# Vector-engine schedule of the RWKV chunk phase: the removal product and the beta scaling are redistributed over the gaps of the inverse levels

A Trainium2 kernel in raw Bass, reviewed for correctness before it was run.

## The reference

~~~python
import numpy as np
import jax
import jax.numpy as jnp
from jax import lax
D_MODEL = 1024
BATCH = 1
SEQ = 2048
DEPTH = 1
GRID_W = 64
CTX_LEN = 256
RET_HEAD_DIM = 128
RET_WIDTH = D_MODEL // 2
RET_HEADS = RET_WIDTH // RET_HEAD_DIM
RET_CHUNK = 128
RET_EPS = 1e-5
ROPE_BASE = 10000.0
RWKV_HEAD_DIM = 64
RWKV_WIDTH = D_MODEL // 2
RWKV_HEADS = RWKV_WIDTH // RWKV_HEAD_DIM
DECAY_LORA = 64
ICLR_LORA = 64
GATE_LORA = 128
RWKV_EPS = 64e-5
N_EXPERTS = 16
EXPERT_FF = 1024
CAPACITY_FACTOR = 2
N_MOD = 6
NORM_EPS = 1e-6
STATE_SIZES = (RET_WIDTH, RET_WIDTH, RWKV_WIDTH, RWKV_WIDTH, DECAY_LORA, ICLR_LORA)
QUERY_SIZES = (RET_WIDTH, RET_WIDTH, RWKV_WIDTH, GATE_LORA, 2 * D_MODEL)
STATE_COLS = sum(STATE_SIZES)
IN_COLS = STATE_COLS + sum(QUERY_SIZES)
SHIFT_STATE_COLS = 2 * RWKV_WIDTH + DECAY_LORA + ICLR_LORA
SHIFT_QUERY_COLS = RWKV_WIDTH + GATE_LORA
SHIFT_COLS = SHIFT_STATE_COLS + SHIFT_QUERY_COLS
kernel_name = 'hybrid_retention_rwkv7_ecmoe_dit_layer'
def _split(z, sizes):
    offs = np.cumsum((0,) + tuple(sizes))
    return [z[..., int(offs[i]):int(offs[i + 1])] for i in range(len(sizes))]
def _ident(a):
    return a
def _flip(a):
    return a[:, ::-1]
def _heads(a, dim):
    return a.reshape(a.shape[:-1] + (a.shape[-1] // dim, dim))
def _rmsnorm(x, g):
    xf = x.astype(jnp.float32)
    y = xf * lax.rsqrt(jnp.mean(xf * xf, axis=-1, keepdims=True) + NORM_EPS)
    return (y * g.astype(jnp.float32)).astype(x.dtype)
def _head_norm(x, eps):
    xf = x.astype(jnp.float32)
    mu = jnp.mean(xf, axis=-1, keepdims=True)
    var = jnp.mean(jnp.square(xf - mu), axis=-1, keepdims=True)
    y = (xf - mu) * lax.rsqrt(var + eps)
    return y.reshape(y.shape[:-2] + (-1,))
def _rope_2d(x):
    n = x.shape[1]
    t = jnp.arange(n)
    half = x.shape[-1] // 2
    nfreq = half // 2
    inv = ROPE_BASE ** (-jnp.arange(nfreq, dtype=jnp.float32) / nfreq)
    ang = jnp.concatenate([(t // GRID_W).astype(jnp.float32)[:, None] * inv,
                           (t % GRID_W).astype(jnp.float32)[:, None] * inv], axis=-1)
    cos = jnp.cos(ang)[None, :, None, :].astype(x.dtype)
    sin = jnp.sin(ang)[None, :, None, :].astype(x.dtype)
    x1, x2 = x[..., :half], x[..., half:]
    return jnp.concatenate([x1 * cos - x2 * sin, x1 * sin + x2 * cos], axis=-1)
def _centred_shift(p, mu):
    prev = jnp.pad(p[:, :-1], ((0, 0), (1, 0), (0, 0)))
    nxt = jnp.pad(p[:, 1:], ((0, 0), (0, 1), (0, 0)))
    return p + mu[0] * (prev - p) + mu[1] * (nxt - p)
def _retention_chunkwise(q, k, v, log_gamma, r0):
    b, t, h, _ = q.shape
    dv = v.shape[-1]
    n_chunks = t // RET_CHUNK
    lg = log_gamma.astype(jnp.float32)
    pos = jnp.arange(RET_CHUNK, dtype=jnp.float32)
    diff = pos[:, None] - pos[None, :]
    intra = jnp.where(diff >= 0, jnp.exp(lg[:, None, None] * jnp.maximum(diff, 0.0)), 0.0)
    cross = jnp.exp(lg[None, :] * (pos[:, None] + 1.0))
    tail = jnp.exp(lg[None, :] * (RET_CHUNK - 1.0 - pos[:, None]))
    chunk_decay = jnp.exp(lg * RET_CHUNK)
    def to_chunks(a):
        a = a.astype(jnp.float32).reshape(b, n_chunks, RET_CHUNK, h, a.shape[-1])
        return jnp.moveaxis(a, 1, 0)
    def step(r, xs):
        qc, kc, vc = xs
        s = jnp.einsum('bihd,bjhd->bhij', qc, kc) * intra
        o = (jnp.einsum('bhij,bjhe->bihe', s, vc)
             + jnp.einsum('bihd,bhde->bihe', qc, r) * cross[None, :, :, None])
        r = r * chunk_decay[None, :, None, None] + jnp.einsum('bjhd,bjhe->bhde', kc * tail[None, :, :, None], vc)
        return r, o
    r_final, o = lax.scan(step, r0.astype(jnp.float32), (to_chunks(q), to_chunks(k), to_chunks(v)))
    o = jnp.moveaxis(o, 0, 1).reshape(b, t, h, dv)
    return o.astype(v.dtype), r_final
def _retention_final_state(k, v, log_gamma):
    t = k.shape[1]
    w = jnp.exp(log_gamma[None, :] * (t - 1.0 - jnp.arange(t, dtype=jnp.float32)[:, None]))
    return jnp.einsum('bjhd,bjhe->bhde', k.astype(jnp.float32) * w[None, :, :, None], v.astype(jnp.float32))
def _rwkv7_scan(s0, w, k, v, kk, a, r=None):
    seq = [w, k, v, kk, a] + ([] if r is None else [r])
    xs = tuple(jnp.moveaxis(t.astype(jnp.float32), 1, 0) for t in seq)
    def step(s, xt):
        wt, kt, vt, kkt, at = xt[:5]
        sa = jnp.einsum('bhvk,bhk->bhv', s, -kkt)
        s = (s * wt[:, :, None, :] + sa[..., None] * (kkt * at)[:, :, None, :]
             + vt[..., None] * kt[:, :, None, :])
        if r is None:
            return s, None
        return s, jnp.einsum('bhvk,bhk->bhv', s, xt[5])
    s, ys = lax.scan(step, s0, xs)
    if r is None:
        return s, None
    return s, jnp.moveaxis(ys, 0, 1).astype(v.dtype)
def _side_state(h, lp, latent):
    z = h @ lp['w_in'][:, :STATE_COLS]
    ret_k, ret_v = _split(z[..., :2 * RET_WIDTH], (RET_WIDTH, RET_WIDTH))
    zr = _centred_shift(z[..., 2 * RET_WIDTH:], lp['rwkv_mu'][:, :SHIFT_STATE_COLS])
    k, v, wd, ad = _split(zr, (RWKV_WIDTH, RWKV_WIDTH, DECAY_LORA, ICLR_LORA))
    ret_k = _heads(ret_k, RET_HEAD_DIM) * (RET_HEAD_DIM ** -0.5)
    if latent:
        ret_k = _rope_2d(ret_k)
    kk = _heads(k * lp['rwkv_k_k'], RWKV_HEAD_DIM).astype(jnp.float32)
    kk = kk * lax.rsqrt(jnp.sum(kk * kk, axis=-1, keepdims=True) + 1e-12)
    u = lp['rwkv_w0'][:, None, None, :] + jnp.einsum('btr,drc->dbtc', jnp.tanh(wd), lp['rwkv_w2'])
    w = jnp.exp(-jnp.exp(-jax.nn.softplus(-u.astype(jnp.float32)) - 0.5))
    a = jax.nn.sigmoid(lp['rwkv_a0'][:, None, None, :] + jnp.einsum('btr,drc->dbtc', ad, lp['rwkv_a2']))
    k_dir = k[None] * (1.0 + (a - 1.0) * lp['rwkv_k_a'])
    return {'ret_k': ret_k, 'ret_v': _heads(ret_v, RET_HEAD_DIM), 'kk': kk,
            'w': _heads(w, RWKV_HEAD_DIM), 'a': _heads(a, RWKV_HEAD_DIM),
            'k': _heads(k_dir, RWKV_HEAD_DIM), 'v': _heads(v, RWKV_HEAD_DIM)}
def _side_query(h, lp, latent):
    z = h @ lp['w_in'][:, STATE_COLS:]
    ret_q, ret_g = _split(z[..., :2 * RET_WIDTH], (RET_WIDTH, RET_WIDTH))
    zr = _centred_shift(z[..., 2 * RET_WIDTH:2 * RET_WIDTH + SHIFT_QUERY_COLS], lp['rwkv_mu'][:, SHIFT_STATE_COLS:])
    r, gd = _split(zr, (RWKV_WIDTH, GATE_LORA))
    merge = z[..., 2 * RET_WIDTH + SHIFT_QUERY_COLS:]
    ret_q = _heads(ret_q, RET_HEAD_DIM)
    if latent:
        ret_q = _rope_2d(ret_q)
    return {'ret_q': ret_q, 'ret_g': ret_g, 'r': _heads(r, RWKV_HEAD_DIM),
            'rwkv_g': jax.nn.sigmoid(gd) @ lp['rwkv_g2'], 'merge': jax.nn.sigmoid(merge)}
def _branch_merge(ret_o, rwkv_o, st, qu, lp):
    dt = qu['ret_g'].dtype
    y_ret = (jax.nn.silu(qu['ret_g']) * (_head_norm(ret_o, RET_EPS) * lp['ret_gn_g']).astype(dt)) @ lp['w_br_ret']
    r_k = lp['rwkv_r_k'].reshape(RWKV_HEADS, RWKV_HEAD_DIM)
    bonus = jnp.sum(qu['r'][None] * st['k'] * r_k, axis=-1, keepdims=True).sum(0) * st['v']
    y_rw = (_head_norm(rwkv_o, RWKV_EPS) * lp['rwkv_ln_g'] + lp['rwkv_ln_b']).astype(dt)
    y_rw = ((y_rw + bonus.reshape(bonus.shape[:-2] + (-1,))) * qu['rwkv_g']) @ lp['w_br_rwkv']
    g_ret, g_rw = jnp.split(qu['merge'], 2, axis=-1)
    return (g_ret * y_ret + g_rw * y_rw) @ lp['w_out']
def _token_mixer(h_lat, h_ctx, lp, ctx_out):
    st_l = _side_state(h_lat, lp, True)
    qu_l = _side_query(h_lat, lp, True)
    st_c = _side_state(h_ctx, lp, False)
    qu_c = _side_query(h_ctx, lp, False) if ctx_out else None
    log_gamma = -jnp.exp(lp['ret_log_decay'].astype(jnp.float32))
    b = h_lat.shape[0]
    zero_ret = jnp.zeros((b, RET_HEADS, RET_HEAD_DIM, RET_HEAD_DIM), jnp.float32)
    zero_rw = jnp.zeros((b, RWKV_HEADS, RWKV_HEAD_DIM, RWKV_HEAD_DIM), jnp.float32)
    ret_l, rw_l, ret_c, rw_c = [], [], [], []
    for d, f in enumerate((_ident, _flip)):
        if ctx_out:
            o, r_state = _retention_chunkwise(f(qu_c['ret_q']), f(st_c['ret_k']), f(st_c['ret_v']), log_gamma[d], zero_ret)
            ret_c.append(f(o))
        else:
            r_state = _retention_final_state(f(st_c['ret_k']), f(st_c['ret_v']), log_gamma[d])
        o, _ = _retention_chunkwise(f(qu_l['ret_q']), f(st_l['ret_k']), f(st_l['ret_v']), log_gamma[d], r_state)
        ret_l.append(f(o))
        s_state, o = _rwkv7_scan(zero_rw, f(st_c['w'][d]), f(st_c['k'][d]), f(st_c['v']), f(st_c['kk']),
                                 f(st_c['a'][d]), f(qu_c['r']) if ctx_out else None)
        if ctx_out:
            rw_c.append(f(o))
        _, o = _rwkv7_scan(s_state, f(st_l['w'][d]), f(st_l['k'][d]), f(st_l['v']), f(st_l['kk']),
                           f(st_l['a'][d]), f(qu_l['r']))
        rw_l.append(f(o))
    y_lat = _branch_merge(ret_l[0] + ret_l[1], rw_l[0] + rw_l[1], st_l, qu_l, lp)
    y_ctx = _branch_merge(ret_c[0] + ret_c[1], rw_c[0] + rw_c[1], st_c, qu_c, lp) if ctx_out else None
    return y_lat, y_ctx
def _expert_choice_ffn(h, w_router, w_gate, w_up, w_down):
    b, n, d = h.shape
    cap = CAPACITY_FACTOR * n // N_EXPERTS
    aff = jax.nn.softmax((h @ w_router).astype(jnp.float32), axis=-1)
    gate, idx = lax.top_k(jnp.swapaxes(aff, 1, 2), cap)
    xg = jax.vmap(lambda hb, ib: hb[ib])(h, idx)
    hid = jax.nn.silu(jnp.einsum('becd,edf->becf', xg, w_gate)) * jnp.einsum('becd,edf->becf', xg, w_up)
    out = jnp.einsum('becf,efd->becd', hid, w_down) * gate[..., None].astype(h.dtype)
    return jax.vmap(lambda ob, ib: jnp.zeros((n, d), ob.dtype).at[ib.reshape(-1)].add(ob.reshape(-1, d)))(out, idx)
def setup_inputs(seed: int = 0) -> dict:
    key = jax.random.key(seed)
    ks = iter(jax.random.split(key, 32))
    f32 = jnp.float32
    def nrm(shape, scale):
        return scale * jax.random.normal(next(ks), shape, f32)
    L, D = DEPTH, D_MODEL
    ret_init = jnp.log(-jnp.log1p(-(2.0 ** (-5.0 - jnp.arange(RET_HEADS, dtype=f32)))))
    return {
        'x': nrm((BATCH, SEQ, D), 1.0),
        'c': nrm((BATCH, D), 1.0),
        'ctx': nrm((BATCH, CTX_LEN, D), 1.0),
        'c_ctx': nrm((D,), 1.0),
        'w_mod': nrm((L, D, N_MOD * D), 0.5 * D ** -0.5),
        'b_mod': nrm((L, N_MOD * D), 0.02),
        'norm_g': 1.0 + nrm((L, 4, D), 0.05),
        'w_in': nrm((L, D, IN_COLS), D ** -0.5),
        'ret_log_decay': ret_init[None, None, :] + nrm((L, 2, RET_HEADS), 0.1),
        'ret_gn_g': 1.0 + nrm((L, RET_WIDTH), 0.05),
        'rwkv_mu': jax.random.uniform(next(ks), (L, 2, SHIFT_COLS), f32, 0.0, 0.5),
        'rwkv_k_k': 0.85 + nrm((L, RWKV_WIDTH), 0.05),
        'rwkv_k_a': 1.0 + nrm((L, RWKV_WIDTH), 0.05),
        'rwkv_r_k': nrm((L, RWKV_WIDTH), 0.1),
        'rwkv_w0': jax.random.uniform(next(ks), (L, 2, RWKV_WIDTH), f32, -6.0, 0.0),
        'rwkv_w2': nrm((L, 2, DECAY_LORA, RWKV_WIDTH), 0.5 * DECAY_LORA ** -0.5),
        'rwkv_a0': nrm((L, 2, RWKV_WIDTH), 0.1),
        'rwkv_a2': nrm((L, 2, ICLR_LORA, RWKV_WIDTH), ICLR_LORA ** -0.5),
        'rwkv_g2': nrm((L, GATE_LORA, RWKV_WIDTH), GATE_LORA ** -0.5),
        'rwkv_ln_g': 1.0 + nrm((L, RWKV_WIDTH), 0.05),
        'rwkv_ln_b': nrm((L, RWKV_WIDTH), 0.02),
        'w_br_ret': nrm((L, RET_WIDTH, D), RET_WIDTH ** -0.5),
        'w_br_rwkv': nrm((L, RWKV_WIDTH, D), RWKV_WIDTH ** -0.5),
        'w_out': nrm((L, D, D), D ** -0.5),
        'w_router': nrm((L, D, N_EXPERTS), D ** -0.5),
        'w_gate': nrm((L, N_EXPERTS, D, EXPERT_FF), D ** -0.5),
        'w_up': nrm((L, N_EXPERTS, D, EXPERT_FF), D ** -0.5),
        'w_down': nrm((L, N_EXPERTS, EXPERT_FF, D), EXPERT_FF ** -0.5),
    }
def reference(x, c, ctx, c_ctx, w_mod, b_mod, norm_g, w_in, ret_log_decay, ret_gn_g, rwkv_mu,
              rwkv_k_k, rwkv_k_a, rwkv_r_k, rwkv_w0, rwkv_w2, rwkv_a0, rwkv_a2, rwkv_g2,
              rwkv_ln_g, rwkv_ln_b, w_br_ret, w_br_rwkv, w_out, w_router, w_gate, w_up, w_down):
    for l in range(DEPTH):
        last = l == DEPTH - 1
        lp = {'w_in': w_in[l], 'ret_log_decay': ret_log_decay[l], 'ret_gn_g': ret_gn_g[l],
              'rwkv_mu': rwkv_mu[l], 'rwkv_k_k': rwkv_k_k[l], 'rwkv_k_a': rwkv_k_a[l], 'rwkv_r_k': rwkv_r_k[l],
              'rwkv_w0': rwkv_w0[l], 'rwkv_w2': rwkv_w2[l], 'rwkv_a0': rwkv_a0[l], 'rwkv_a2': rwkv_a2[l],
              'rwkv_g2': rwkv_g2[l], 'rwkv_ln_g': rwkv_ln_g[l], 'rwkv_ln_b': rwkv_ln_b[l],
              'w_br_ret': w_br_ret[l], 'w_br_rwkv': w_br_rwkv[l], 'w_out': w_out[l]}
        ng = norm_g[l]
        sh1, sc1, g1, sh2, sc2, g2 = jnp.split((jax.nn.silu(c) @ w_mod[l] + b_mod[l])[:, None, :], N_MOD, axis=-1)
        csh1, csc1, cg1, csh2, csc2, cg2 = jnp.split(jax.nn.silu(c_ctx) @ w_mod[l] + b_mod[l], N_MOD, axis=-1)
        h_lat = _rmsnorm(x, ng[0]) * (1.0 + sc1) + sh1
        h_ctx = _rmsnorm(ctx, ng[0]) * (1.0 + csc1) + csh1
        y_lat, y_ctx = _token_mixer(h_lat, h_ctx, lp, not last)
        x = x + g1 * _rmsnorm(y_lat, ng[1])
        h2 = _rmsnorm(x, ng[2]) * (1.0 + sc2) + sh2
        x = x + g2 * _rmsnorm(_expert_choice_ffn(h2, w_router[l], w_gate[l], w_up[l], w_down[l]), ng[3])
        if not last:
            ctx = ctx + cg1 * _rmsnorm(y_ctx, ng[1])
            hc2 = _rmsnorm(ctx, ng[2]) * (1.0 + csc2) + csh2
            ctx = ctx + cg2 * _rmsnorm(_expert_choice_ffn(hc2, w_router[l], w_gate[l], w_up[l], w_down[l]), ng[3])
    return x
_drawn_inputs = setup_inputs
def setup_inputs(seed=0):
    import zlib
    import numpy as np
    out = dict(_drawn_inputs(seed))
    spreads = {}
    factors = {'rwkv_ln_b': 7.867, 'rwkv_a0': 3.592, 'rwkv_w2': 2.667}
    for name, (base, spread) in spreads.items():
        noise = np.random.default_rng([zlib.crc32(name.encode()), seed]).standard_normal(out[name].shape)
        drawn = base * np.exp(spread * noise) if base else spread * noise
        out[name] = jnp.asarray(drawn.astype(out[name].dtype))
    for name, factor in factors.items():
        out[name] = (out[name] * factor).astype(out[name].dtype)
    return out
~~~

## The kernel before

This version passed the check below.

Parts that the change does not touch are left out, as marked.

~~~python
from contextlib import ExitStack
import numpy as np
import concourse.bass as bass
from concourse import mybir
F32 = mybir.dt.float32
F32R = mybir.dt.float32r
BF16 = mybir.dt.bfloat16
I32 = mybir.dt.int32
U32 = mybir.dt.uint32
ALU = mybir.AluOpType
ACT = mybir.ActivationFunctionType
AX = mybir.AxisListType
P = 128
D = 1024
KT = D // P
CTX, LAT = 256, 2048
TOK = CTX + LAT
NT = TOK // P
CT = CTX // P
RH, RD = 4, 128
WH, WD = 8, 64
HALF = 512
NE, CAP, FF = 16, 256, 1024
MOD = 6 * D
XW = D + NE
EPS = 1e-6
RET_EPS, RWKV_EPS = 1e-5, 64e-5
DEC = float(np.exp(-0.5))
ds = bass.ds
Z_RK, Z_RV, Z_K, Z_V, Z_WA, Z_GD, Z_RQ, Z_R, Z_RG, Z_MG = 0, 4, 8, 12, 16, 17, 18, 22, 26, 30
NZ = 46
START = 0
class Room:
# ... lines 34 to 47 left out
    def sb(self, name, shape, dt=F32):
        return self.stack.enter_context(self.nc.sbuf_tensor(f"{self.tag}__{name}", list(shape), dt))
    def ps(self, name, shape, dt=F32):
        return self.stack.enter_context(self.nc.psum_tensor(f"{self.tag}__{name}", list(shape), dt))
    def sem(self, name, start=None):
        self.sems.append((self.nc.alloc_semaphore(f"{self.tag}__{name}"), self.start if start is None else start))
# ... lines 54 to 75 left out
def projection(nc, T):
    EARLY = 2 * D // 256
    with Room(nc, "prj") as room:
# ... lines 79 to 93 left out
        early = {n: nc.alloc_semaphore(f"prj__{n}") for n in (
            "zeroed", "const_in", "rows_in", "silu_ok", "turn_ok", "cond_ok", "made", "moved", "added", "mod_ok")}
        early["wm_in"] = [nc.alloc_semaphore(f"prj__wm_in{g}") for g in range(EARLY)]
        project(nc, T, ident, pick, rowmod, scale, biasT, cond, (w, w_in), (xin, x_in), (ones, g2, mu, par, chan_in), (small, gain, early))
def rwkv_chunks(nc, T, hold):
    C, HC, NG, GH, LEV, B = P, 64, 2, 4, 5, 4
    SLABS = 2 * NT
    LAST = SLABS - 1
    with Room(nc, "rwc") as room:
# ... lines 103 to 117 left out
        aS = [sb(f"aS{d}", [P, C]) for d in range(2)]
        sg, L, D, D2, e_bk, e_rho, e_al, av, kd, bb, bon = [sb(n, [P, 4, C]) for n in (
            "sg", "L", "D", "D2", "e_bk", "e_rho", "e_al", "av", "kd", "bb", "bon")]
        AR = [sb(f"AR{u}", [P, 4, 2, C]) for u in range(B)]
        beta, kappa = [sb(n, [P, 4, C]) for n in ("beta", "kappa")]
        BK = [sb(f"BK{u}", [P, WH, 4, HC]) for u in range(B)]
        beta_t, kappa_t, v_t = [[sb(f"{n}{u}", [P, HALF]) for u in range(B)] for n in ("beta_t", "kappa_t", "v_t")]
# ... lines 125 to 129 left out
        H = [sb(f"H{d}", [P, 4, WD]) for d in range(2)]
        Hb = [sb(f"Hb{d}", [P, 4, WD]) for d in range(2)]
        fl = sb("fl", [P, 2, 4])
        F = [sb(f"F{u}", [P, 2, 4, WD]) for u in range(B)]
        dl = [sb(f"dl{d}", [P, 4]) for d in range(2)]
        bo = sb("bo", [P, C])
        XB, TP = [[room.ps(f"{n}{g}", [P, 512]) for g in range(NG)] for n in ("XB", "TP")]
        TTP, EB = [room.ps(n, [P, 512]) for n in ("TTP", "EB")]
        PB = [room.ps(f"PB{t}", [P, 512]) for t in range(2)]
        MB, RB = (XB, TP), (EB, PB[0])
# ... lines 140 to 149 left out
        N = dict(um=1, am=1, m1=2, trm=3, bonm=1, t0m=2, xm=2 * LEV, tm=2 * LEV, ttm=LEV, em=2, gm=6, vm0=1, vm1=1, rhm0=1, rhm1=1, uum0=1, uum1=1, ym0=1, ym1=1, sm0=1, sm1=1,
# ... lines 151 to 154 left out
        S = {n: sem(n) for n in N}
        y_out, b_out = [sem(f"y_out{t}") for t in range(2)], sem("b_out")
        block = room.block()
        NLD = 8
        NCONST = 9
        def at(name, j, k=None):
            return N[name] * j + (N[name] if k is None else k) + START
        def slab_at(j):
            i, d = j // 2, j % 2
            return i * C if d == 0 else (NT + 1 - i) % NT * C
        @block.sync
        def _(sp):
# ... lines 167 to 173 left out
            def load(j):
# ... lines 175 to 181 left out
                for n in names:
                    rows = T[n][:, ds(c, C)].rearrange("(q p) t -> p q t", p=P)
                    if n != "vS":
                        sp.dma_start(ld[d][n][:, :, :], rows).then_inc(lds[d], 16)
                        continue
                    sp.dma_start(ld[d][n][0:HC, :, :], rows[0:HC, :, :]).then_inc(lds[d], 16)
                    for s in range(2):
                        sp.dma_start(ld[d][n][HC:P, :, side(s)], rows[HC:P, :, side(1 - s)]).then_inc(lds[d], 16)
            def store_bonus(j):
                sp.wait_ge(S["bonc"], at("bonc", j))
# ... lines 192 to 292 left out
        def _(act):
# ... lines 294 to 306 left out
            def scale_bk(j):
                x1, s1, x2, s2 = scales(j)
                act.wait_ge(S["dd2"], at("dd2", j))
                if j:
                    act.wait_ge(S["kappad"], at("kappad", j - 1))
                act.activation(e_bk[:, :, :], x1[:, :, :], ACT.Exp, scale=s1).then_inc(S["ebk"], 1)
            def scale_al(j):
                x1, s1, x2, s2 = scales(j)
# ... lines 315 to 356 left out
            def solved(j, t):
                act.wait_ge(S[f"uum{t}"], at(f"uum{t}", j))
                cp(U[t][:, :], PB[t][:, 0:256], f"uc{t}")
            def outputs(j, t):
                act.wait_ge(S[f"ym{t}"], at(f"ym{t}", j))
                if j:
                    act.wait_ge(y_out[t], 32 * j + START)
                cp(yo[t][:, :], PB[t][:, 256:512], f"yc{t}")
            def inverses(j):
                for g in range(NG):
                    act.wait_ge(S["tm"], at("tm", j, 2 * LEV - 1 + g))
                    if j:
                        act.wait_ge(S["em"], at("em", j - 1, g + 1))
                        act.wait_ge(S["imt"], at("imt", j - 1, g + 1))
                    cp(T32[:, g, :, :], h4(TP[g]), "t32")
                act.wait_ge(S["ttm"], at("ttm", j))
                if j:
                    act.wait_ge(S["gd"], at("gd", j - 1))
                    act.wait_ge(S["tth"], at("tth", j - 1))
                cp(TT32[:, :, :, :].rearrange("p g h c -> p (g h c)"), TTP[:, :], "tt32")
            decays(0)
            learning(0)
            scale_bk(0)
            scale_al(0)
            scale_rho(0)
            carry(0)
            act.wait_ge(const_in, 16 * NCONST + START)
            act.activation(ident2b[:, :], ident2[:, :], ACT.Copy).then_inc(copy_ok, 1)
            act.activation(firstb[:, :, :], first[:, :, :], ACT.Copy).then_inc(copy_ok, 1)
            for g in range(NG):
                coupling(0, g)
            for k in range(3):
                turned(0, k)
            decays(1)
            learning(1)
            bonus(0)
            copies(0, 0)
            for h in range(SLABS + 2):
                n, inverting, prepare = h + 1, h < SLABS, h + 1 < SLABS
                if exists(h - 2):
                    right_side(h - 2, 1)
                if inverting:
                    copies(1, h)
                if exists(h - 2):
                    solved(h - 2, 1)
                if prepare:
                    scale_bk(n)
                if inverting:
                    copies(2, h)
                if prepare:
                    scale_al(n)
                if exists(h - 1):
                    right_side(h - 1, 0)
                if inverting:
                    copies(3, h)
                if prepare:
                    scale_rho(n)
                if exists(h - 2):
                    outputs(h - 2, 1)
                if exists(h - 1):
                    solved(h - 1, 0)
                if inverting:
                    copies(4, h)
                if prepare:
                    carry(n)
                if inverting:
                    inverses(h)
                if prepare:
                    coupling(n, 0)
                if exists(h - 1):
                    outputs(h - 1, 0)
                if h + 2 < SLABS:
                    decays(h + 2)
                if prepare:
                    coupling(n, 1)
                    for k in range(3):
                        turned(n, k)
                if prepare:
                    copies(0, n)
                if h + 2 < SLABS:
                    learning(h + 2)
                if prepare:
                    bonus(n)
        @block.vector
        def _(ve):
            tt = ve.tensor_tensor
            def running(j):
                ve.wait_ge(S["sgu"], at("sgu", j))
                if j:
                    ve.wait_ge(S["dld"], at("dld", j - 1))
                ve.tensor_tensor_scan(L[:, :, :].rearrange("p q t -> p (q t)"), scanm[:, :, :].rearrange("p q t -> p (q t)"),
                                      sg[:, :, :].rearrange("p q t -> p (q t)"), 0.0, ALU.mult, ALU.add).then_inc(S["scan"], 1)
            def key1(j):
                ve.wait_ge(lds[j % 2], 16 * NLD * (j // 2 + 1) + START)
                ve.wait_ge(S["asg"], at("asg", j))
                if j:
                    ve.wait_ge(S["bonp"], at("bonp", j - 1))
                ve.scalar_tensor_tensor(kd[:, :, :], av[:, :, :], -1.0, ld[j % 2]["kka"][:, :, :], ALU.add, ALU.mult).then_inc(S["kd1"], 1)
            def centred(j):
                ve.wait_ge(S["scan"], at("scan", j))
                if j:
                    for n in ("ebk", "eal", "erho"):
                        ve.wait_ge(S[n], at(n, j - 1))
                tt(halves(D), halves(L), halves(L)[:, :, :, 31:32].to_broadcast([P, 4, 2, HC]), ALU.subtract).then_inc(S["dd"], 1)
            def key2(j):
                ve.wait_ge(S["kd1"], at("kd1", j))
                tt(kd[:, :, :], kd[:, :, :], ld[j % 2]["kS"][:, :, :], ALU.add).then_inc(S["kd2"], 1)
            def exclusive(j):
                ve.wait_ge(S["dd"], at("dd", j))
                tt(D2[:, :, :], D[:, :, :], sg[:, :, :], ALU.subtract).then_inc(S["dd2"], 1)
            def removal(j):
                ve.scalar_tensor_tensor(bb[:, :, :], av[:, :, :], -1.0, ld[j % 2]["kkn"][:, :, :], ALU.mult, ALU.mult).then_inc(S["bd"], 1)
            def carried(j):
                d = j % 2
                upto, after = halves(L)[:, :, :, 31], halves(D)[:, :, :, HC - 1]
                enter, leave = (upto, after) if d == 0 else (after, upto)
                s, o = turn_of(j, 0), turn_of(j, 1)
                if j:
                    ve.wait_ge(S["fex"], at("fex", j - 1))
                if j >= 2:
                    ve.wait_ge(S["dld"], at("dld", j - 2))
                tt(fl[:, 0, :], enter[:, :, s], dl[d][:, :], ALU.add)
                tt(fl[:, 1, :], enter[:, :, o], leave[:, :, s], ALU.add).then_inc(S["fld"], 1)
                ve.wait_ge(S["fld"], at("fld", j))
                ve.tensor_copy(dl[d][:, :], leave[:, :, o]).then_inc(S["dld"], 1)
            def scaled(j):
                ve.wait_ge(S["ebk"], at("ebk", j))
                ve.wait_ge(S["bd"], at("bd", j))
                if j:
                    ve.wait_ge(S["trm"], at("trm", j - 1))
                for out, rows, signal in ((beta, bb, "betad"), (kappa, kd, "kappad")):
                    tt(out[0:HC, :, :], rows[0:HC, :, :], e_bk[0:HC, :, :], ALU.mult)
                    for s in range(2):
                        ins = tt(out[HC:P, :, side(s)], rows[HC:P, :, side(1 - s)], e_bk[HC:P, :, side(1 - s)], ALU.mult)
                    ins.then_inc(S[signal], 1)
            def masked(j, z):
                ve.wait_ge(S["m1"], at("m1", j, z + 1))
                if j >= B:
                    ve.wait_ge(S["ym1"], at("ym1", j - B))
                for o in range(2):
                    tt(BK[j % B][:, GH * z + o:GH * z + o + 3:2, :, :].rearrange("p q k c -> p q (k c)"),
                       MB[z][o][:, :].rearrange("p (q m) -> p q m", q=2),
                       quad[:, j % 2, :, :].rearrange("p k c -> p (k c)")[:, None, :].to_broadcast([P, 2, 4 * HC]), ALU.mult).then_inc(S["m1d"], 1)
            def seeds(j, g):
                ve.wait_ge(S["atb"], at("atb", j, g + 1))
                if j:
                    ve.wait_ge(S["ttm"], at("ttm", j - 1))
                tt(Xb[:, g, :, :], ATb[:, g, :, :], firstb[:, j % 2, None, :].to_broadcast([P, GH, HC]), ALU.mult).then_inc(S["xb0"], 1)
                ve.wait_ge(S["xb0"], at("xb0", j, g + 1))
                tt(TTb[:, g, :, :], Xb[:, g, :, :], ident2b[:, None, :].to_broadcast([P, GH, HC]), ALU.add).then_inc(S["tt0"], 1)
            def levels(l, j):
                for g in range(NG):
                    ve.wait_ge(S["xm"], at("xm", j, 2 * l + g + 1))
                    tt(Xb[:, g, :, :], h4(XB[g]), level[:, j % 2, l, None, :].to_broadcast([P, GH, HC]), ALU.mult).then_inc(S["xd"], 1)
            def errors(j, g):
                ve.wait_ge(S["em"], at("em", j, g + 1))
                ve.wait_ge(S["imt"], at("imt", j, g + 1))
                tt(Er[:, g, :, :], h4(RB[g]), ImT[:, g, :, :], ALU.add).then_inc(S["ed"], 1)
            def rounded_error(j, g):
                ve.wait_ge(S["ed"], at("ed", j, g + 1))
                ve.tensor_copy(ErH[:, g, :, :], Er[:, g, :, :]).then_inc(S["erc"], 1)
            def refine(r, j, g):
                ve.wait_ge(S["gm"], at("gm", j, 2 * r + g + 1))
                if r == 2:
                    ve.wait_ge(S["tti"], at("tti", j))
                tt(Gr[j % 2][:, g, :, :], h4(RB[g]), (TTm if r == 2 else TT32)[:, g, :, :], ALU.add).then_inc(S["gd"], 1)
            def state(j, t):
                d = j % 2
                u, k = (j, 1) if t == 0 else (j + 2, 0)
                ve.wait_ge(S[f"sm{t}"], at(f"sm{t}", j))
                tt(H[d][:, :, :], EB[:, 0:256].rearrange("p (q c) -> p q c", q=4), Hb[d][:, :, :], ALU.add).then_inc(S[f"hadd{t}"], 1)
                ve.wait_ge(S["fex"], at("fex", u))
                ve.wait_ge(S[f"hadd{t}"], at(f"hadd{t}", j))
                tt(Hb[d][:, :, :], H[d][:, :, :], F[u % B][:, k, :, :], ALU.mult).then_inc(S[f"hup{t}"], 1)
            ve.wait_ge(scan_in, 16 + START)
            running(0)
            for part in (key1, centred, key2, exclusive, removal):
                part(0)
            ve.wait_ge(zero_ok, 1 + START)
            carried(0)
            scaled(0)
            ve.wait_ge(const_in, 16 * NCONST + START)
            ve.wait_ge(copy_ok, 2 + START)
            for z in range(2):
                masked(0, z)
            for g in range(NG):
                seeds(0, g)
            running(1)
            for h in range(SLABS + 2):
                n, inverting, prepare = h + 1, h < SLABS, h + 1 < SLABS
                if inverting:
                    levels(0, h)
                if exists(h - 1):
                    refine(1, h - 1, 0)
                    refine(1, h - 1, 1)
                if prepare:
                    centred(n)
                if inverting:
                    levels(1, h)
                if prepare:
                    exclusive(n)
                if exists(h - 1):
                    refine(2, h - 1, 0)
                    refine(2, h - 1, 1)
                if prepare:
                    key1(n)
                if inverting:
                    levels(2, h)
                if prepare:
                    key2(n)
                if exists(h - 2) and exists(h):
                    state(h - 2, 1)
                if inverting:
                    levels(3, h)
                if prepare:
                    removal(n)
                    scaled(n)
                    carried(n)
                if inverting:
                    levels(4, h)
                if prepare:
                    masked(n, 0)
                if exists(h - 1):
                    state(h - 1, 0)
                if prepare:
                    masked(n, 1)
                    for g in range(NG):
                        seeds(n, g)
                if inverting:
                    for g in range(NG):
                        errors(h, g)
                        rounded_error(h, g)
                    refine(0, h, 0)
                    refine(0, h, 1)
                if h + 2 < SLABS:
                    running(h + 2)
        @block.tensor
        def _(pe):
            mm = pe.matmul
            def decays(j):
                d = j % 2
                pe.wait_ge(lws[d], 32 * (j // 2 + 1) + START)
                if j:
                    pe.wait_ge(S["asg"], at("asg", j - 1))
                if j >= 4:
                    pe.wait_ge(S["yc1"], at("yc1", j - 4))
                for q in range(4):
                    m = mm(f4(PB[1])[:, q, :], w2[:, d, q * P:q * P + P], wS[d][:, :], start=True, stop=True)
                m.then_inc(S["um"], 1)
            def learning(j):
                d = j % 2
                pe.wait_ge(S["sgu"], at("sgu", j))
                for q in range(4):
                    m = mm(f4(PB[1])[:, q, :], a2[:, d, q * P:q * P + P], aS[d][:, :], start=True, stop=True)
                m.then_inc(S["am"], 1)
            def pairs(j, z):
                u = j % B
                if z == 0:
                    for n in ("betad", "kappad", "al", "rho"):
                        pe.wait_ge(S[n], at(n, j))
                    if j:
                        pe.wait_ge(S["xd"], at("xd", j - 1))
                elif j:
                    pe.wait_ge(S["t32"], at("t32", j - 1))
                for q in (2 * z, 2 * z + 1):
                    for k, src in enumerate((beta, kappa)):
                        for e in range(2):
                            for s in range(2):
                                c = 256 * (q % 2) + 128 * k
                                m = mm(MB[z][s][side(e ^ s), c:c + 128].rearrange("p (a c) -> p a c", a=2), src[side(e), q, side(e ^ s)],
                                       AR[u][side(e), q, :, side(s)], start=True, stop=True)
                m.then_inc(S["m1"], 1)
            def turn(j, k):
                if k == 0:
                    pe.wait_ge(lds[j % 2], 16 * NLD * (j // 2 + 1) + START)
                    if j:
                        pe.wait_ge(S["tt32"], at("tt32", j - 1))
                else:
                    pe.wait_ge(S["m1d"], at("m1d", j, k))
                dst, src = ((TTP, ld[j % 2]["vS"]), (XB[0], beta), (XB[1], kappa))[k]
                for q in range(4):
                    m = pe.transpose(f4(dst)[:, q, :], src[:, q, :], ident[:, :])
                m.then_inc(S["trm"], 1)
            def bonus(j):
                pe.wait_ge(S["trc"], at("trc", j, 2))
                pe.wait_ge(S["bonp"], at("bonp", j))
                for q in range(4):
                    m = mm(XB[0][32 * q:32 * q + 32, 0:C], ones32[:, :], bon[:, q, :], start=True, stop=True, skip_group_check=True)
                m.then_inc(S["bonm"], 1)
            def inverse_seed(j):
                pe.wait_ge(S["m1d"], at("m1d", j))
                pe.wait_ge(S["trc"], at("trc", j, 1))
                for g in range(NG):
                    pe.wait_ge(S["tt0"], at("tt0", j, g + 1))
                    for h in range(GH):
                        for z in map(side, range(2)):
                            mm(h4(TP[g])[z, h, :], TTb[z, g, h, :], ident2b[z, :], start=(h == 0), stop=False, skip_group_check=True)
                    for z in map(side, range(2)):
                        m = mm(TTP[z, 256 * g:256 * g + 256], ident2b[z, :], TTb[z, g, :, :].rearrange("p h c -> p (h c)"),
                               start=(g == 0), stop=False, skip_group_check=True)
                    m.then_inc(S["t0m"], 1)
            def couple(l, j):
                if l == 0:
                    pe.wait_ge(S["bonc"], at("bonc", j))
                    pe.wait_ge(S["trc"], at("trc", j, 3))
                for g in range(NG):
                    pe.wait_ge(S["tbc"], at("tbc", j, 2 * l + g + 1))
                    for h in range(GH):
                        for z in map(side, range(2)):
                            m = mm(h4(XB[g])[z, h, :], ATb[z, g, h, :], Tb[z, g, h, :], start=True, stop=True)
                    m.then_inc(S["xm"], 1)
            def double(l, j):
                for g in range(NG):
                    pe.wait_ge(S["xd"], at("xd", j, 2 * l + g + 1))
                    if l and g == 0:
                        pe.wait_ge(S["ttc"], at("ttc", j, l))
                    for h in range(GH):
                        for z in map(side, range(2)):
                            m = mm(h4(TP[g])[z, h, :], TTb[z, g, h, :], Xb[z, g, h, :], start=False, stop=l == LEV - 1, skip_group_check=True)
                    m.then_inc(S["tm"], 1)
                    for h in range(GH):
                        c = 256 * g + HC * h
                        for z in map(side, range(2)):
                            m = mm(TTP[z, c:c + HC], Xb[z, g, h, :], TTb[z, g, h, :], start=False, stop=l == LEV - 1, skip_group_check=True)
                m.then_inc(S["ttm"], 1)
            def errors(j, g):
                pe.wait_ge(S["t32"], at("t32", j, g + 1))
                if g == 0 and j:
                    pe.wait_ge(S["hadd0"], at("hadd0", j - 1))
                if g == 1 and j:
                    pe.wait_ge(S["yc0"], at("yc0", j - 1))
                for h in range(GH):
                    for z in map(side, range(2)):
                        m = mm(h4(RB[g])[z, h, :], BK[j % B][z, GH * g + h, 0, :], T32[z, g, h, :], start=True, stop=True)
                m.then_inc(S["em"], 1)
            def refine(r, j, g):
                if r == 0:
                    pe.wait_ge(S["erc"], at("erc", j, g + 1))
                    pe.wait_ge(S["tth"], at("tth", j))
                else:
                    pe.wait_ge(S["gd"], at("gd", j, 2 * (r - 1) + g + 1))
# ... lines 698 to 740 left out
            def state(j, t):
# ... lines 742 to 746 left out
                for key, val in ((kappa_t[u], v_t[u]), (beta_t[u], U[t])):
                    for q in range(4):
                        for e in range(2):
                            r = side(e ^ s)
                            m = mm(EB[side(e), part(0, q)], key[r, head(q, e)], val[r, part(0, q) if val is U[t] else head(q, e)],
                                   start=(val is not U[t] and q == 0), stop=val is U[t], skip_group_check=True)
                m.then_inc(S[f"sm{t}"], 1)
            def outputs(j, t):
# ... lines 755 to 777 left out
            for h in range(SLABS + 2):
                p, n, inverting, prepare = h - 1, h + 1, h < SLABS, h + 1 < SLABS
                if exists(h - 2):
                    values(h - 2, 1)
# ... lines 782 to 820 left out
                if inverting:
                    double(4, h)
                if prepare:
                    pairs(n, 0)
                if exists(p):
                    outputs(p, 0)
                if prepare:
                    pairs(n, 1)
                    turn(n, 0)
                if inverting:
                    errors(h, 0)
                if prepare:
                    turn(n, 1)
                    turn(n, 2)
                if inverting:
                    errors(h, 1)
                if prepare:
                    inverse_seed(n)
                if inverting:
# ... lines 840 to 842 left out
                if inverting:
                    refine(0, h, 1)
                if prepare:
                    bonus(n)
def rwkv_mix(nc, T, hold, carry):
    NL, W, NB, NM, NS, NG, B = LAT // P, 512, LAT // 512, KT, 4, 4, 3
    UNITS = 2 * NM * NB
# ... lines 850 to 852 left out
    FIRST, LAST = NM, UNITS + 2
# ... lines 854 to 1265 left out
def mixer_output(nc, T, top, hold):
    NL, NW = LAT // P, 6
    with Room(nc, "mxo") as room:
# ... lines 1269 to 1295 left out
        msrc = T["mixT"].rearrange("(k p) t -> p k t", p=P)
        rows = lambda n: slice(n * P, (n + 1) * P)
        block = room.block()
        @block.sync
        def _(sp):
            def load_m(n):
                sp.dma_start(m[n % 2], msrc[:, :, rows(n)]).then_inc(m_in[n % 2], 16)
            def load_x(n):
                sp.dma_start(x[n % 2][:, :], T["tokens"][CTX + n * P:CTX + (n + 1) * P, :]).then_inc(x_in[n % 2], 16)
            def put(n):
                sp.wait_ge(x1_ok, n + 1 + START)
                sp.dma_start(T["x1"][rows(n), :], x1[n % 2][:, :]).then_inc(x1_out[n % 2], 16)
            def put_modulated(n):
                sp.wait_ge(xh_ok, n + 1 + START)
                sp.dma_start(T["xh"][rows(n), 0:D], xh[n % 2][:, :]).then_inc(xh_out[n % 2], 16)
            for k in range(4, NW):
                sp.dma_start(stage[k], wsrc[k]).then_inc(w_in[k], 16)
# ... lines 1313 to 1343 left out
            sp.wait_ge(ar_ok, 1 + START)
            with nc.allow_non_contiguous_dma("affinities behind the rows of the tokens"):
                sp.dma_start(T["xh"][:, D:XW].rearrange("(n p) e -> p n e", p=P), ar[:, :, :]).then_inc(top["aff_out"], 16)
            for u in range(2):
# ... lines 1348 to 1516 left out
def choose(nc, T, top, first):
    SEG = LAT // 8
    ROUNDS = 15
    HI, LO, NF = 32, 8, 2
    MAGIC = 1.5 * 2.0 ** 23
# ... lines 1522 to 1690 left out
def experts(nc, T, top, first):
    NC, W = 6, 512
    ALL = NE * NC
    ZEROED = 16
    START = 1
    with Room(nc, "exp", start=START) as room:
# ... lines 1697 to 1702 left out
        hh, hl = sb("hh", [P, 8, CAP], F32R), sb("hl", [P, 8, CAP], F32R)
        rows = [[first["tab"][:, 2 * u + t, :] for t in range(2)] for u in range(2)]
        gsc = [sb(f"gsc{u}", [P, 2]) for u in range(2)]
        acc = [room.ps(f"acc{a}", [P, 2, W]) for a in range(3)]
# ... lines 1707 to 1748 left out
        def _(gp):
# ... lines 1750 to 1756 left out
            def body(u, i, n):
# ... lines 1758 to 1762 left out
                def scatter(half, t, landed):
                    gp.indirect_dma_start(moe[half], bass.IndirectOffsetOnAxis(offs[u][t][:, 0:1], 0), rows[u][t][:, half * W:(half + 1) * W], None,
                                          compute_op=ALU.add).then_inc(landed, 16)
                gp.wait_ge(rows_ok, n * 2 + 2 + START)
# ... lines 1767 to 1941 left out
def output(nc, T, first):
    NL, B, W = LAT // (2 * P), 4, 2
# ... lines 1944 to 2009 left out
def project(nc, T, ident, pick, rowmod, scale, biasT, cond, weights, tokens, channels, modulation):
    (w, w_in), (xin, x_in), (ones, g2, mu, par, chan_in), (small, gain, early) = weights, tokens, channels, modulation
    EARLY, LATE = 2 * D // 256, 4 * D // 256
    BLOCKS = [(0, CTX)] + [(CTX + 512 * b, 512) for b in range(4)]
    ORDER = [(0,) + t for t in CTX_TILES] + [(b,) + t for b in range(1, 5) for t in LAT_TILES]
    S = len(ORDER)
    base = [0] + [len(CTX_TILES) + len(LAT_TILES) * (b - 1) for b in range(1, 5)]
    MU = {"k": 0, "v": 4, "wa": 8, "r": 9, "gd": 13}
# ... lines 2018 to 2045 left out
    with Room(nc, "fro", start=0) as room:
# ... lines 2047 to 2061 left out
        XY = [pool[:, 2048 + 1032 * u:2048 + 1032 * u + 1032].rearrange("p (a t) -> p a t", a=2) for u in range(4)]
# ... lines 2063 to 2076 left out
        kkn_out, kka_out, rrk_out, g_out = [[sem(f"{n}{u}") for u in range(2)] for n in ("kkn_out", "kka_out", "rrk_out", "g_out")]
        (const_ok, keep_ok, sums, root, recips, scaled, turned, hv_a, hv_v, hi_done, lo_done, mod_made, mod_moved, mod_added,
         late_ok, late_t, late_r, late_out, zeroed, zero_out) = [sem(n) for n in (
            "const_ok", "keep_ok", "sums", "root", "recips", "scaled", "turned", "hv_a", "hv_v", "hi_done", "lo_done", "mod_made", "mod_moved",
            "mod_added", "late_ok", "late_t", "late_r", "late_out", "zeroed", "zero_out")]
        (halo_in, halo_kept, half, shifted, squared, kka_ok, rrk_ok, tanh_ok, sig_ok, summed, read, recip, kkn_ok) = [sem(n) for n in (
# ... lines 2083 to 2087 left out
        DRAIN = 10
# ... lines 2089 to 2200 left out
        def _(act):
# ... lines 2202 to 2209 left out
            def scale_rows(n):
                act.wait_ge(recips, n + 1)
                act.activation(xin[n % 3][:, :], xin[n % 3][:, :], ACT.Copy, scale=rs[n % 2][:, 0:1]).then_inc(scaled, 1)
            def apply(n):
                r = int(n < CT)
# ... lines 2215 to 2322 left out
        def _(pe):
            def turn(n):
                pe.wait_ge(scaled, n + 1)
                if n >= 2:
                    pe.wait_ge(hv_a, n)
# ... lines 2328 to 2402 left out
        def _(ve):
            def inverse(n):
                u = n % 2
                ve.wait_ge(root, n + 1)
                if n >= 2:
                    ve.wait_ge(scaled, n - 1)
                ve.reciprocal(rs[u][:, :], rt[u][:, :]).then_inc(recips, 1)
            def apply(n):
# ... lines 2411 to 2516 left out
def retention(nc, T, hold, carry):
    C, NB = P, 8
    KS = RD ** -0.5
    LAST = NT - 1
    back = [1, 0] + list(range(LAST, 1, -1))
    with Room(nc, "ret") as room:
# ... lines 2523 to 2557 left out
        lat = lambda b: slice(b * 2 * C, (b + 1) * 2 * C)
        rows = lambda z, n, c: T["zT"][z * P:(z + n) * P, c].rearrange("(q p) t -> p q t", p=P)
        heads = lambda t: t.rearrange("p (h c) -> p h c", h=RH)
        block = room.block()
        @block.sync
        def _(sp):
            def load_v(i, c):
                sp.dma_start(vb[i % 2], rows(Z_RV, 4, c)).then_inc(v_in[i % 2], 16)
            def load_x(i, z, b):
                sp.dma_start(xb[i % 2][:, :, :], rows(z, 4, pair(b))).then_inc(x_in[i % 2], 16)
            sp.dma_start(kR[:, :, 0:CTX], rows(Z_RK, 4, slice(0, CTX))).then_inc(kc_in, 16)
            load_x(1, Z_RK, NB - 1)
            load_v(1, pair(NB - 1))
# ... lines 2571 to 2587 left out
            def load_g(b):
# ... lines 2589 to 2591 left out
                else:
                    sp.wait_ge(y_ok, 2 * (b - 1) + START)
                sp.dma_start(vb[i % 2], rows(Z_RG, 4, pair(b))).then_inc(v_in[i % 2], 16)
            for b in range(2):
                load_q(b)
# ... lines 2597 to 2714 left out
        def _(ve):
# ... lines 2716 to 2799 left out
            def normed(n):
# ... lines 2801 to 2813 left out
                ins.then_inc(aggr, 1)
            def scaled(n):
                u = n % 2
                ve.wait_ge(rooted, n - 1 + START)
# ... lines 2818 to 2829 left out
            for n in range(2, NT):
# ... lines 2831 to 2837 left out
                if n > 2:
                    gate(n - 1)
                scaled(n)
            gate(LAST)
        @block.tensor
        def _(pe):
# ... lines 2844 to 2910 left out
            def outputs(n):
# ... lines 2912 to 2925 left out
                for q in range(2):
                    for a in range(2):
                        for x, st in ((qf[u], Rf[u][:, q * 256:(q + 1) * 256]), (qb[u], Rb[:, n, q, :])):
                            for j in range(2):
                                r = slice(64 * j, 64 * j + 64)
                                m = mm(out(q, j), x[r, (2 * q + a) * C:(2 * q + a + 1) * C], st[r, a * RD:(a + 1) * RD], start=False,
                                       stop=(a == 1 and x is qb[u]), skip_group_check=True)
                m.then_inc(o_made, 1)
            def turn_rows(n):
# ... lines 2935 to 2975 left out
CTX_TILES, LAT_TILES = tile_order()
def shape_constants():
# ... lines 2978 to 2982 left out
    out["cosT"] = np.tile(np.cos(ang).T, (2, 1)).astype(f)
    out["sinT"] = np.tile(np.sin(ang).T, (2, 1)).astype(f)
# ... lines 2985 to 2998 left out
    out["pick2"] = np.tile(np.eye(32, 2, dtype=f), (4, 1))
    out["pick16"] = np.tile(np.eye(32, NE, dtype=f), (4, 1))
# ... lines 3001 to 3006 left out
    out["ident2"] = np.tile(np.eye(64, dtype=f), (2, 1))
# ... lines 3008 to 3018 left out
    out["bits"] = np.tile(np.arange(1, 4, dtype=np.int32)[None, :] << np.arange(28, -1, -2, dtype=np.int32)[:, None], (P, 1, 1))
    out["blocks"] = np.tile((np.arange(P) % 8 * 2 + np.arange(2)[:, None]).reshape(1, -1), (P, 1)).astype(f)
# ... lines 3021 to 3023 left out
INPUTS = ("c", "c_ctx", "b_mod", "norm_g", "ret_log_decay", "ret_gn_g", "rwkv_w0",
          "rwkv_w2", "rwkv_a0", "rwkv_a2", "rwkv_g2", "rwkv_ln_g", "rwkv_ln_b", "w_br_ret", "w_br_rwkv", "w_out", "w_router")
SCRATCH = {"mod_rows": [2, MOD], "zT": [NZ * P, TOK], "kS": [HALF, TOK], "kkn": [HALF, TOK], "kka": [HALF, TOK], "vS": [HALF, TOK],
# ... lines 3027 to 3046 left out
def build(nc, arrays):
    T = {n: nc.dram_tensor(f"in_{n}", list(v.shape), I32 if v.dtype == np.int32 else F32, kind="ExternalInput").ap()
         for n, v in arrays.items()}
    for n, shape in SCRATCH.items():
        T[n] = nc.dram_tensor(f"s_{n}", shape, F32).ap()
    T["out"] = nc.dram_tensor("out", [LAT, D], F32, kind="ExternalOutput").ap()
# ... lines 3053 to 3078 left out
~~~

## The change

The vector engine has waiting time between the levels of the chunk inverse, and this version moves work for the next slab into it. `removal(n)` now runs directly after `key1(n)`. The lower-partition half of `beta` becomes `scaled_lower(n)`, issued before `levels(3, h)`. What remains in `scaled(n)` is shorter, so `betad` and `kappad` reach the tensor engine sooner while the arithmetic stays the same.

~~~diff
--- before.py
+++ after.py
@@ -478,15 +478,18 @@
                 tt(fl[:, 0, :], enter[:, :, s], dl[d][:, :], ALU.add)
                 tt(fl[:, 1, :], enter[:, :, o], leave[:, :, s], ALU.add).then_inc(S["fld"], 1)
                 ve.wait_ge(S["fld"], at("fld", j))
                 ve.tensor_copy(dl[d][:, :], leave[:, :, o]).then_inc(S["dld"], 1)
-            def scaled(j):
+            def scaled_lower(j):
                 ve.wait_ge(S["ebk"], at("ebk", j))
                 ve.wait_ge(S["bd"], at("bd", j))
                 if j:
                     ve.wait_ge(S["trm"], at("trm", j - 1))
+                tt(beta[0:HC, :, :], bb[0:HC, :, :], e_bk[0:HC, :, :], ALU.mult)
+            def scaled(j):
                 for out, rows, signal in ((beta, bb, "betad"), (kappa, kd, "kappad")):
-                    tt(out[0:HC, :, :], rows[0:HC, :, :], e_bk[0:HC, :, :], ALU.mult)
+                    if out is kappa:
+                        tt(out[0:HC, :, :], rows[0:HC, :, :], e_bk[0:HC, :, :], ALU.mult)
                     for s in range(2):
                         ins = tt(out[HC:P, :, side(s)], rows[HC:P, :, side(1 - s)], e_bk[HC:P, :, side(1 - s)], ALU.mult)
                     ins.then_inc(S[signal], 1)
             def masked(j, z):
@@ -533,8 +536,9 @@
             for part in (key1, centred, key2, exclusive, removal):
                 part(0)
             ve.wait_ge(zero_ok, 1 + START)
             carried(0)
+            scaled_lower(0)
             scaled(0)
             ve.wait_ge(const_in, 16 * NCONST + START)
             ve.wait_ge(copy_ok, 2 + START)
             for z in range(2):
@@ -559,18 +563,20 @@
                     refine(2, h - 1, 0)
                     refine(2, h - 1, 1)
                 if prepare:
                     key1(n)
+                    removal(n)
                 if inverting:
                     levels(2, h)
                 if prepare:
                     key2(n)
                 if exists(h - 2) and exists(h):
                     state(h - 2, 1)
+                if prepare:
+                    scaled_lower(n)
                 if inverting:
                     levels(3, h)
                 if prepare:
-                    removal(n)
                     scaled(n)
                     carried(n)
                 if inverting:
                     levels(4, h)
~~~

## The check

The check is the build for the chip, then a run in the instruction-level simulator with its race detector on. The run must end, and the outputs must be finite and agree with the reference within bounds. The ways it can end:

A. it passes
B. a data race: two accesses to the same memory (SBUF, PSUM or DRAM) that nothing orders, a PSUM bank conflict among them
C. a semaphore race: a wait that different increments can meet, or an increment or clear that is not ordered with a wait and can change what the wait sees
D. deadlock or hang: instructions wait on each other for ever, whether the build finds the cycle, the simulator stops, or the run times out
E. NaN or inf turns up in an output or on the way
F. wrong values: finite, but they differ from the reference by more than the check allows
G. a read of memory that was never written or still holds another tile's data, or an access out of bounds
H. the build refuses the kernel: no space, an operand or instruction that the hardware rules do not allow, or a check of the builder such as low-precision accumulation
I. the chip stops the program with an error

## The review, before the run

**Deadlock.** `scaled_lower(n)` adds waits ahead of `levels(3, h)`.
- `ebk(n)` comes from `scale_bk(n)`, which ScalarE issues before `copies(2, h)`. `couple(2, h)` needs those copies through `tbc`, so a finished `levels(2, h)` already implies `ebk(n)`.
- `bd(n)` is raised earlier on the same queue.
- `trm` at slab n-1 is three turns of slab h, which PE issued in trip h-1.

No cycle appears.

**`beta`, lower half.** The old readers are `pairs(h, z)` and `turn(h, 1)` on PE. `ve.wait_ge(S["trm"], at("trm", j - 1))` moved with the write and covers both. The upper half comes later on the same engine and is disjoint. `betad` sits on the last upper product, so it also covers the lower one. Safe.

**`e_bk`.** The next write waits for `kappad(j - 1)`, which is still raised after the last read. Safe.

**`bb` and `av`.**
- `removal(n)` overwrites `bb` after `masked(n-1)`, whose `m1` wait follows `betad(n-1)`.
- `av` is ready through the `asg` wait in `key1`.
- Both vector reads of `av` precede `bd`. Safe.

**`ld` buffers.** `bd(n)` now fires before `key2(n)` reads `kS`. The refill waits in `load` are not shown. A refill that also waits for `bonp` would still be ordered, if `bonp` follows `kd2` as the names suggest. This is a secondary doubt.

**Counts.** Each slab still raises `bd`, `betad` and `kappad` once. The start-up calls `scaled_lower(0)` before `scaled(0)`.

**`kd`, the least trusted place.**
- `key2(j)` writes `kd` in place and raises `kd2`. `scaled(j)` reads it in the `kappa` products. Neither the old nor the new `scaled` waits on `kd2`.
- Formerly `removal` followed `key2`, so `ve.wait_ge(S["bd"], at("bd", j))` also proved `key2` complete, because completions on one engine are in order.
- Now the loop order is `key1`, `removal`, `levels(2)`, `key2`, `scaled_lower`, `levels(3)`, `scaled`. `bd(n)` is raised before `key2(n)` and proves nothing about it.

Another wait might supply the order:
- For h >= 2, `state(h - 2, 1)` runs after `key2(n)` and waits on its own `hadd1`. That add follows `key2` on the queue, so `kd` is ordered.
- For h = 0 and h = 1, `exists(h - 2)` is false and that call is absent. The vector waits left between `key2(n)` and the `kappa` reads are `ebk(n)`, `bd(n)`, `trm(h)` and the two `xm` waits of level 3.
- `ebk(1)` depends on `dd2(1)`, raised before `key1(1)`.
- `bd(1)` is satisfied at value 2, before `key2(1)` issues.
- `trm(0)` belongs to slab 0.

So for slabs 1 and 2 the write of `kd` by `key2` and its read in `scaled` are a read-after-write on one engine with no semaphore between them. The start-up for slab 0 keeps the old order and is covered.

The intervening operations are unlikely to satisfy the detector. The surrounding code adds same-engine waits across intervening operations too: `centred` waits for `scan`, `key2` waits for `kd1` across `levels(2)`, and `carried` waits for `dld` from two slabs earlier. The Trainium skill's VectorE page says the DRAIN between vector operations does not make such a read safe. It does report that one intervening operation removed the stale read in measurement, so values may well be right while the access is still unordered.

**Shapes and numerics.** The slices, dtypes and products are unchanged, and every byte of `beta` and `kappa` is still written. No new allocation or operand form appears.

Chances: A 0.13, B 0.81, C 0.01, D 0.02, E 0.005, F 0.01, G 0.005, H 0.005, I 0.005.

Forecast: B

## The result

The version failed with a data race.

~~~text
RaceCondition: Single-core race (core 0)
READ(rwc__kd) without proper synchronization with prior op WRITE(rwc__kd) which is DVE instruction #685, but this READ is only synchronized with DVE instructions through #684.
Prior Instruction I-15274 : DVE TensorTensor wait:S[rwc__kd1]>=2 out=[dt.float32@rwc__kd_set:[[512, 128], [1, 512]]] in=[dt.float32@rwc__kd_set:[[512, 128], [1, 512]], dt.float32@rwc__kS1_set:[[512, 128], [1, 512]]] op=AluOpType.add  update:S[rwc__kd2]++1
Current Instruction I-15285 : DVE TensorTensor out=[dt.float32@rwc__kappa_set:[[512, 64], [1, 512]]] in=[dt.float32@rwc__kd_set:[[512, 64], [1, 512]], dt.float32@rwc__e_bk_set:[[512, 64], [1, 512]]] op=AluOpType.mult 
~~~

## The repair

A later version passed the same check. Against the failing version:

~~~diff
--- before.py
+++ after.py
@@ -480,18 +480,19 @@
                 ve.wait_ge(S["fld"], at("fld", j))
                 ve.tensor_copy(dl[d][:, :], leave[:, :, o]).then_inc(S["dld"], 1)
             def scaled_lower(j):
                 ve.wait_ge(S["ebk"], at("ebk", j))
                 ve.wait_ge(S["bd"], at("bd", j))
                 if j:
                     ve.wait_ge(S["trm"], at("trm", j - 1))
                 tt(beta[0:HC, :, :], bb[0:HC, :, :], e_bk[0:HC, :, :], ALU.mult)
             def scaled(j):
+                ve.wait_ge(S["kd2"], at("kd2", j))
                 for out, rows, signal in ((beta, bb, "betad"), (kappa, kd, "kappad")):
                     if out is kappa:
                         tt(out[0:HC, :, :], rows[0:HC, :, :], e_bk[0:HC, :, :], ALU.mult)
                     for s in range(2):
                         ins = tt(out[HC:P, :, side(s)], rows[HC:P, :, side(1 - s)], e_bk[HC:P, :, side(1 - s)], ALU.mult)
                     ins.then_inc(S[signal], 1)
             def masked(j, z):
                 ve.wait_ge(S["m1"], at("m1", j, z + 1))
                 if j >= B:
~~~

## Why

**The fault.** `key2(j)` writes `kd` in place and raises `kd2`:

`tt(kd[:, :, :], kd[:, :, :], ld[j % 2]["kS"][:, :, :], ALU.add).then_inc(S["kd2"], 1)`

`scaled(j)` then reads `kd` in the `kappa` products. Neither version waits on `kd2` there. The earlier version was ordered by accident of position. Its queue ran `key1`, `levels(2)`, `key2`, `levels(3)`, `removal`, `scaled`, so `ve.wait_ge(S["bd"], at("bd", j))` waited for `removal`, a later operation than `key2` on the same engine.

The change puts `removal(n)` directly after `key1(n)`. The wait on `bd` is textually unchanged, but it now proves only what precedes `key2(n)`.

**Matching the message.**
- The prior instruction is an add on `kd` with `rwc__kS1_set` as an input, so j is odd. `key1` raises `kd1` once per slab and `START` is 0, so `kd1` >= 2 is j = 1. This is `key2(1)`, in trip h = 0.
- The current instruction writes 64 partitions of `kappa` over all 512 columns (an upper product writes half of the columns), so it is the lower `kappa` product of `scaled(1)`.
- The names run from I-15274 to I-15285, a distance of 11. Counting each wait and each product after `key2(1)` gives four in `scaled_lower(1)`, four in `levels(3, 0)`, two upper `beta` products, then the lower `kappa` product. That is 11. A call of `state` in between would add five. The count therefore fits a trip in which `exists(h - 2)` is false, assuming that each wait takes a name.

The tool says that the read is synchronized through #684, one short of `key2(1)` at #685. In code order the vector operation just before `key2(1)` is the second product of `levels(2, 0)`. Its `xd` can return to the vector engine through `double`, the ScalarE copies, `couple` and the `xm` wait of level 3. That explains #684, though most of the ScalarE copies are left out and the numbering rule is not printed.

**Other trips.** By the code, slab 2 (h = 1) is open in the same way. From h = 2 on, `state(h - 2, 1)` waits on its own `hadd1`, raised after `key2(n)`, which restores the order. The run stopped at the first report, so neither statement is shown by it.

**The repair.** It adds one line at the head of `scaled`: `ve.wait_ge(S["kd2"], at("kd2", j))`. That waits for completion of the very write that is read, on every slab, wherever `removal` stands. It is a cure and does not merely silence the check. It cannot deadlock, because `key2(j)` precedes `scaled(j)` on the same queue in both the start-up and the loop.

The line also stands ahead of the two upper `beta` products, which do not read `kd`. Placing it just before the lower `kappa` product should serve as well (not run). The early `removal(n)`, `scaled_lower` and its waits all stay in the version that passed, so the check accepts the moves once that wait is present.

**Not settled.** Nothing shows whether the failing version's values were wrong, nor what the new wait costs in time.

## On a chip

Harm is unlikely at this distance: the Trainium skill's VectorE page says the flush between vector operations does not make a same-engine read-after-write safe, yet also reports that one intervening vector operation removed the stale read in measurement. By the code, five vector operations and two `xm` waits stand between `key2(1)` and the read. No chip run of this kernel is shown.

## The review in hindsight

The review forecast B and named the buffer, the write, the read and the trip. The deciding step was to ask what the unchanged wait proved before and after the move: "`bd(n)` is raised before `key2(n)` and proves nothing about it." It then looked for a substitute wait and found one only where `state(h - 2, 1)` runs, which left slabs 1 and 2. The tool reported slab 1.

Its chain for level 3, "`tbc`, then `tm`, then `xd` of level 2", agrees with the tool's limit of #684, the instruction just before `key2(1)`.

Its secondary doubt, that `bd(n)` now fires before `key2(n)` reads `kS` and might release a refill too early, did not come true. The repaired version keeps the early `bd` and passed. The waits in `load` are left out above, so this could not have been closed by reading. No real flaw shows in the argument.

## What to carry to other kernels

When an operation that raises a semaphore is moved earlier on its engine, list every wait on that semaphore and every earlier operation on the queue whose completion those waits were proving by position. For each producer that the signal has moved ahead of, find another wait before the reader that proves its completion, or add one, even on the same engine. Check the first trips of a pipelined loop separately, because a guarded call that supplies the order in steady state may be absent there.
